# A change to a kernel

A Trainium2 kernel in raw Bass. Each change is traced through the code before it is run; then its result is given, and at the end why.

## The inputs

From the reference program:

~~~python
D_MODEL = 1024
BATCH = 1
SEQ = 1024
DEPTH = 1
CHUNK = 64
GMLP_BLOCK = 128
GMLP_WIDTH = D_MODEL
GMLP_GROUPS = 8
GMLP_GROUP_DIM = GMLP_WIDTH // GMLP_GROUPS
CONV_WIDTH = D_MODEL
CONV_K = 3
PEER_HEADS = 8
PEER_KEY_DIM = 256
PEER_HALF = PEER_KEY_DIM // 2
PEER_N_KEYS = 128
PEER_N_EXPERTS = PEER_N_KEYS * PEER_N_KEYS
PEER_TOPK = 16
PEER_TOKEN_BLOCK = 128
IN_COLS = 2 * GMLP_WIDTH + 3 * CONV_WIDTH + 2 * D_MODEL
DEEPNORM_ALPHA = (2.0 * DEPTH) ** 0.25
DEEPNORM_BETA = (8.0 * DEPTH) ** -0.25
LN_EPS = 1e-5
kernel_name = "hybrid_gmlp_shortconv_peer_deepnorm_adaln"
_drawn_inputs = setup_inputs
def setup_inputs(seed: int = 0) -> dict:
    key = jax.random.key(seed)
    ks = jax.random.split(key, 24)
    nrm = lambda k, shape, s: jax.random.normal(k, shape, jnp.float32) * s
    L, D = DEPTH, D_MODEL
    gate_bias = jnp.concatenate([jnp.zeros((2 * D,)), jnp.ones((D,))] * 2)
    return {
        "x": nrm(ks[0], (BATCH, SEQ, D), 1.0),
        "c": nrm(ks[1], (BATCH, D), 1.0),
        "w_cond": nrm(ks[2], (L, D, 6 * D), 0.5 * D ** -0.5),
        "b_cond": gate_bias[None] + nrm(ks[3], (L, 6 * D), 0.02),
        "w_in": nrm(ks[4], (L, D, IN_COLS), D ** -0.5),
        "gmlp_ln_g": 1.0 + nrm(ks[5], (L, GMLP_WIDTH), 0.05),
        "gmlp_ln_b": nrm(ks[6], (L, GMLP_WIDTH), 0.02),
        "w_spatial": nrm(ks[7], (L, GMLP_GROUPS, GMLP_BLOCK, GMLP_BLOCK), GMLP_BLOCK ** -0.5),
        "b_spatial": 1.0 + nrm(ks[8], (L, GMLP_GROUPS, GMLP_BLOCK), 0.1),
        "conv_w": nrm(ks[9], (L, CONV_K, CONV_WIDTH), CONV_K ** -0.5),
        "p_a": nrm(ks[10], (L, GMLP_WIDTH, D), DEEPNORM_BETA * GMLP_WIDTH ** -0.5),
        "p_b": nrm(ks[11], (L, CONV_WIDTH, D), DEEPNORM_BETA * CONV_WIDTH ** -0.5),
        "w_o": nrm(ks[12], (L, D, D), DEEPNORM_BETA * D ** -0.5),
        "ln1_g": 1.0 + nrm(ks[13], (L, D), 0.05),
        "ln1_b": nrm(ks[14], (L, D), 0.02),
        "w_q_peer": nrm(ks[15], (L, D, PEER_HEADS * PEER_KEY_DIM), D ** -0.5),
        "sub_keys": nrm(ks[16], (L, PEER_HEADS, 2, PEER_N_KEYS, PEER_HALF), PEER_HALF ** -0.5),
        "expert_u": nrm(ks[17], (L, PEER_N_EXPERTS, D), D ** -0.5),
        "expert_v": nrm(ks[18], (L, PEER_N_EXPERTS, D), DEEPNORM_BETA),
        "ln2_g": 1.0 + nrm(ks[19], (L, D), 0.05),
        "ln2_b": nrm(ks[20], (L, D), 0.02),
    }
def setup_inputs(seed=0):
    import zlib
    import numpy as np
    out = dict(_drawn_inputs(seed))
    spreads = {}
    factors = {'gmlp_ln_b': 4.299, 'ln2_b': 2.951}
    for name, (base, spread) in spreads.items():
        noise = np.random.default_rng([zlib.crc32(name.encode()), seed]).standard_normal(out[name].shape)
        drawn = base * np.exp(spread * noise) if base else spread * noise
        out[name] = __import__('jax').numpy.asarray(drawn.astype(out[name].dtype))
    for name, factor in factors.items():
        out[name] = (out[name] * factor).astype(out[name].dtype)
    return out
~~~

## The kernel

This version passes the check below. Parts that the changes do not touch are left out, as marked.

~~~python
from contextlib import ExitStack
import numpy as np
import concourse.bass as bass
from concourse import mybir
ALU = mybir.AluOpType
ACT = mybir.ActivationFunctionType
F32 = mybir.dt.float32
F16 = mybir.dt.float16
U32 = mybir.dt.uint32
I32 = mybir.dt.int32
AX_X = mybir.AxisListType.X
P = 128
D = 1024
S = 1024
KD = D // P
NB = S // P
GROUPS = 8
HEADS = 8
NKEYS = 128
TOPK = 16
HT = 512
UC = 256
ALPHA = 2.0 ** 0.25
EPS = 1e-5
WS = 256.0
AS = 16.0
DESCALE = 1.0 / (WS * AS)
GS = 4096.0
LOWEST = -3.0e38
NCOND = 6 * D // UC
N_V, N_CONV, N_U, N_MERGE, N_O = 4, 12, 4, 16, 4
U_V = 0
U_CONV = U_V + N_V
U_U = U_CONV + N_CONV
U_MERGE = U_U + N_U
U_O = U_MERGE + N_MERGE
U_Q = U_O + N_O
NGRP = 32
U_TAIL = U_Q + 2 * HEADS
U_SPREAD = U_TAIL + 2
N_SPREAD = 16
EARLY = (HEADS + 2 + N_SPREAD) // 2
U_VE = U_SPREAD + N_SPREAD
U_LATE = U_VE + 2 * EARLY
T_V = 0
T_CONV = T_V + 8 * N_V
T_U = T_CONV + 4 * N_CONV
T_MERGE = T_U + 4 * N_U
T_O = T_MERGE + 4 * N_MERGE
T_Q = T_O + 8 * N_O
T_TAIL = T_Q + 8 * HEADS
T_SPREAD = T_TAIL + 8
T_LATE = T_SPREAD + 4 * N_SPREAD
COND1 = 2 * D // UC
A_HT = COND1
A_COND2 = A_HT + 16
A_MIX = NCOND + 16
A_H2T = A_MIX + 16
A_IDX = A_H2T + 16
A_END = A_IDX + 6
E_CONV = 1
E_U = E_CONV + 8
E_MERGE = E_U + 4
E_END = E_MERGE + 8
def trunk_layer(nc, x, c_col, w_cond, b_cond, w_front, ln_g, ln_b, w_spat, b_spat, conv_w,
                ln1_g, ln1_b, keys_t, u_units, expert_v, ln2_g, ln2_b, out):
    with ExitStack() as ctx:
        def sb(name, shape, dt=F32):
            return ctx.enter_context(nc.sbuf_tensor(name, shape, dt))
        def sem(name):
            return ctx.enter_context(nc.semaphore(name))
# ... lines 72 to 74 left out
        h_hi = sb("h_hi", [P, KD, S], F16)
        h_lo = sb("h_lo", [P, KD, S], F16)
        R1 = sb("R1", [P, 8192])
        R2 = sb("R2", [P, 8192])
        R3 = sb("R3", [P, 8192 + 2052 + 2048 + 2048])
        par = sb("par", [P, 3, D])
        ring = sb("ring", [P, 4, HT])
        ident = sb("ident", [P, P])
        iota_i = sb("iota_i", [P, P], I32)
        iota16b = sb("iota16b", [P, P], F16)
        iota_f = sb("iota_f", [P, TOPK])
        cw = sb("cw", [P, KD, 3])
        ccol = sb("ccol", [P, KD])
# ... lines 88 to 94 left out
        unread = sb("unread", [P, 1])
        def view(region, at, n, dt=F32):
            v = region[:, at:at + n]
            return v.bitcast(dt) if dt != F32 else v
        def v3(ap, a):
            return ap.rearrange("p (a b) -> p a b", a=a)
        xt = v3(view(R1, 0, 8192), NB)
# ... lines 102 to 137 left out
        i1_all = view(R3, 10244, 1024).rearrange("p (b h k) -> p b h k", b=NB, h=HEADS)
        i2_all = view(R3, 11268, 1024).rearrange("p (b h k) -> p b h k", b=NB, h=HEADS)
        s_all = view(R3, 12292, 1024).rearrange("p (b h k) -> p b h k", b=NB, h=HEADS)
        i1_t = view(R3, 0, 1024)
        i2_t = view(R3, 1024, 1024)
        g_t = view(R3, 2048, 1024)
        glo_t = view(R3, 3072, 1024)
        g16 = view(R3, 4096, 512, F16)
        oh = view(R3, 4608, 4 * 768, F16).rearrange("p (r t c k) -> p r t c k", r=4, t=4, c=3)
        gbuf = [view(R2, 4096 * i, 4096).rearrange("p (k t) -> p k t", t=32) for i in range(2)]
        A_t = v3(view(R2, 0, 4096), 4)
        G_t = view(R2, 4096, 4096).rearrange("p (n j t) -> p n j t", n=32, j=4)
# ... lines 150 to 153 left out
        psU = [ctx.enter_context(nc.psum_tensor(f"psU{i}", [P, 512], F32)) for i in range(4)]
        psX = [ctx.enter_context(nc.psum_tensor(f"psX{i}", [P, 512], F32)) for i in range(4)]
        a_dram = nc.dram_tensor("a_dram", [EARLY, P, 4, S], F32).ap()
        mod_dram = nc.dram_tensor("mod_dram", [1, 6 * D], F32).ap()
        g_dram = nc.dram_tensor("g_dram", [NGRP, P, 32, P], F32).ap()
# ... lines 159 to 170 left out
        a_stored = [sem(f"a_stored{r}") for r in range(4)]
# ... lines 172 to 190 left out
        aux_free = sem("aux_free")
# ... lines 192 to 197 left out
        s_shift = sem("s_shift")
        s_exp = sem("s_exp")
        gate_ready = sem("gate_ready")
        oh_ready = sem("oh_ready")
        g_ready = sem("g_ready")
        g_free = sem("g_free")
        a_free = sem("a_free")
# ... lines 205 to 210 left out
        def wait(eng, s, value):
            if not isinstance(value, int) or value > 0:
                eng.wait_ge(s, value)
        def front_units(rows):
            return w_front[rows].rearrange("p k n -> p (k n)")
        @block.sync
        def _(sp):
# ... lines 218 to 238 left out
            def load_front(n, u):
                sp.wait_ge(lo_done, n - 1)
                sp.dma_start(stage[:, u, :], front_units(n)).then_inc(stage_in[u], 16)
            def load_pairs(first, last):
                with sp.Fori(first // 2, last // 2) as i:
                    for u in range(2):
                        load_front(i * 2 + u, u)
# ... lines 246 to 260 left out
            load_pairs(U_O + 2, U_O + 4)
            def load_u(n, e, p):
                sp.wait_ge(lo_done, n - 1)
                sp.dma_start(stage[:, p, :], u_units[e]).then_inc(stage_in[p], 16)
            def load_v(n, g, half):
                sp.wait_ge(lo_done, n - 1)
                sp.dma_start(stage[:, half, :].rearrange("p (j d) -> p j d", j=4),
                             expert_v[g][:, :, half * HT:half * HT + HT]).then_inc(stage_in[half], 16)
            def load_q(n, h):
                sp.wait_ge(lo_done, n - 1)
                sp.dma_start(stage[:, 0, :], front_units(h + U_Q)).then_inc(stage_in[0], 16)
            def load_gates(g):
                sp.dma_start(G_t, g_dram[g].rearrange("p n (j t) -> p n j t", j=4)).then_inc(g_in, 16)
# ... lines 274 to 277 left out
            with sp.Fori(1, HEADS) as h:
                load_q(h * 2 + U_Q, h)
                load_u(h * 2 + (U_Q + 1), h, 1)
            for k in range(5):
                load_u(U_TAIL + k, HEADS + k, k % 2)
            def spread_unit(b4, n, load):
                for b in range(2):
                    sp.wait_ge(g_free, b4 * 8 + 8 * (b + 1))
                    sp.dma_start(g_dram[:, :, b4 + b, :].rearrange("g p n -> p g n"),
                                 gbuf[b].rearrange("p (g j) t -> p g (j t)", g=NGRP)).then_inc(g_stored[b], 16)
                load(n)
            with sp.Fori(0, 6) as i:
                for u in range(2):
                    spread_unit(i * 4 + 2 * u, i * 2 + (U_SPREAD + 3 + u),
                                lambda n: load_u(n, i * 2 + (HEADS + 5 + u), (1 + u) % 2))
            spread_unit(24, U_VE - 1, lambda n: load_u(n, 2 * EARLY - 1, 1))
            spread_unit(26, U_VE, lambda n: load_v(n, 0, 0))
            spread_unit(28, U_VE + 1, lambda n: load_v(n, 0, 1))
            spread_unit(30, U_VE + 2, lambda n: load_v(n, 1, 0))
            for b in range(2):
                sp.wait_ge(g_stored[b], 16 * 16)
            for r in range(4):
                sp.wait_ge(a_stored[r], 16 * 2 * EARLY)
            sp.dma_start(A_t, a_dram[0]).then_inc(a_in, 16)
            load_gates(0)
            def next_early(c):
                sp.wait_ge(a_free, c + 1)
                sp.dma_start(A_t, a_dram[c + 1]).then_inc(a_in, 16)
                sp.wait_ge(g_used, c + 1)
                load_gates(c + 1)
                load_v(c * 2 + (U_VE + 3), c + 1, 1)
# ... lines 309 to 312 left out
            load_u(U_LATE, 2 * EARLY, 0)
            sp.wait_ge(g_used, EARLY)
            load_gates(EARLY)
            load_u(U_LATE + 1, 2 * EARLY + 1, 1)
            sp.wait_ge(sc_ready, 4 * HEADS)
            sp.dma_start(par[:, 0, :], mod_dram[0, 5 * D:6 * D].partition_broadcast(P)).then_inc(par_in, 16)
            sp.dma_start(par[:, 1, :], ln2_g.partition_broadcast(P)).then_inc(par_in, 16)
            sp.dma_start(par[:, 2, :], ln2_b.partition_broadcast(P)).then_inc(par_in, 16)
            with sp.Fori(0, NGRP - 1 - EARLY) as i:
                for half in range(2):
                    load_u(i * 4 + (U_LATE + 2 + half), i * 2 + (2 * EARLY + 2 + half), half)
                for half in range(2):
                    load_v(i * 4 + (U_LATE + 4 + half), i + EARLY, half)
                sp.wait_ge(g_used, i + (EARLY + 1))
                load_gates(i + (EARLY + 1))
            for half in range(2):
                load_v(4 * NGRP + U_Q + HEADS - 2 + half, NGRP - 1, half)
            for b in range(NB):
                sp.wait_ge(y_ready, b + 1)
                sp.dma_start(out[b * P:(b + 1) * P, :], xt[:, b, :]).then_inc(out_stored, 16)
            sp.wait_ge(out_stored, 16 * NB)
        @block.gpsimd
        def _(pool):
            pool.memset(ident[:, :], 0.0).then_inc(zeroed, 1)
            pool.wait_ge(zeroed, 1)
            pool.affine_select(out=ident[:, :], in_=ident[:, :], compare_op=ALU.not_equal, fill=1.0, base=0,
                               pattern=[[-1, P]], channel_multiplier=1).then_inc(ident_ready, 1)
            pool.iota(iota_i[:, :], pattern=[[1, P]], base=0, channel_multiplier=0).then_inc(ident_ready, 1)
            pool.wait_ge(consts_in, 16 * 5)
            pool.wait_ge(ident_ready, 2)
            pool.memset(ws_t[64:P, :, 0:64], 0.0).then_inc(mask_ready, 1)
            def store_acts(t, g, half):
                for r in range(4):
                    pool.wait_ge(tile_free, t + (r + 1))
                    pool.dma_start(a_dram[g, :, 2 * half + r // 2, (r % 2) * HT:(r % 2 + 1) * HT],
                                   ring[:, r, :]).then_inc(a_stored[r], 16)
            with pool.Fori(0, HEADS // 2) as i:
                for half in range(2):
# ... lines 351 to 360 left out
        def _(act):
            def make_hi(p, pair):
                act.wait_ge(stage_in[p], pair * 16 + 16 * (COND1 // 2 + 1))
                nc.scalar.activation(w_hi[:, p, :], stage[:, p, :], ACT.Copy, scale=WS).then_inc(hi_done, 1)
            def evacuate(t, dst, src, func=ACT.Copy, scale=DESCALE):
                act.wait_ge(tile_ready, t + 1)
                nc.scalar.activation(dst, src, func, scale=scale).then_inc(tile_free, 1)
            def root(k, blocks=slice(0, NB)):
                act.wait_ge(var_ready, k + 1)
                nc.scalar.activation(std[:, blocks], vare[:, blocks], ACT.Sqrt).then_inc(std_ready, 1)
            def feature_unit(t, dst, func=ACT.Copy, scale=DESCALE):
                for j in range(2):
                    for half in range(2):
                        evacuate(t + (2 * j + half), dst[:, j, half * HT:(half + 1) * HT],
                                 psU[2 * j + half][:, :], func, scale)
            def h_hi_tiles(first, done):
                for a in range(16):
                    k, half = a % 8, a // 8
                    act.wait_ge(aux_free, first + a + 1)
                    nc.scalar.activation(h_hi[:, k, half * HT:(half + 1) * HT], ring[:, a % 4, :],
                                         ACT.Copy).then_inc(th_ready, 1)
# ... lines 382 to 418 left out
            h_hi_tiles(A_H2T, 16)
            def early_acts(t, e):
                for r in range(4):
                    wait(act, a_stored[r], e * 16)
                    evacuate(t + r, ring[:, r, :], psU[r][:, :], ACT.Gelu_apprx_tanh)
            def heads(i):
                for q in range(2):
                    h = i * 2 + q
                    wait(act, sc_ready, i * 8 + 4 * (q - 1))
                    feature_unit(i * 16 + (T_Q + 8 * q), qb[q])
                    make_hi(0, h + (U_Q + 2) // 2)
                    wait(act, sc_used, h - 1)
                    for t in range(4):
                        act.wait_ge(sc_ready, i * 8 + (4 * q + t + 1))
                        nc.scalar.activation(sc[q][:, 2 * t:2 * t + 2, :, :].rearrange("p b h k -> p (b h k)"),
                                             psX[t][:, :], ACT.Copy).then_inc(sc_free, 1)
                    early_acts(i * 16 + (T_Q + 8 * q + 4), h)
                    make_hi(1, h + (U_Q + 2) // 2)
            heads(0)
            with act.Fori(1, HEADS // 2) as i:
                heads(i)
            early_acts(T_TAIL, HEADS)
            make_hi(0, (U_TAIL + 2) // 2)
            act.wait_ge(s_shift, 1)
            s_flat = s_all.rearrange("p b h k -> p (b h k)")
            nc.scalar.activation(s_flat, s_flat, ACT.Exp).then_inc(s_exp, 1)
            early_acts(T_TAIL + 4, HEADS + 1)
            make_hi(1, (U_TAIL + 2) // 2)
            def collect(i):
                for u in range(2):
                    e = i * 2 + (HEADS + 2 + u)
                    for r in range(4):
                        wait(act, a_stored[r], e * 16)
                        evacuate(i * 8 + (T_SPREAD + 4 * u + r), ring[:, r, :], psU[r][:, :], ACT.Gelu_apprx_tanh)
                        b = r // 2
                        if r % 2 == 0:
                            wait(act, g_stored[b], i * 32 + 16 * u)
                        for q in range(4):
                            act.wait_ge(g_ready, i * 32 + (16 * u + 4 * r + q + 1))
                            at = 16 * (r % 2) + 4 * q
                            nc.scalar.activation(gbuf[b][:, :, at:at + 4],
                                                 psX[q][:, :].rearrange("p (t k) -> p k t", t=4),
                                                 ACT.Copy, scale=1.0 / GS).then_inc(g_free, 1)
                    make_hi(u, i + (U_SPREAD + 2) // 2)
            collect(0)
            with act.Fori(1, N_SPREAD // 2) as i:
                collect(i)
            def after_v(first, c, pair):
                for half in range(2):
                    act.wait_ge(v_ready, c * 16 + 8 * (half + 1))
                    make_hi(half, pair)
            with act.Fori(0, EARLY) as c:
                after_v(0, c, c + (U_VE + 2) // 2)
            def late_acts(t, g, pair):
                act.wait_ge(a_free, g)
                for half in range(2):
                    feature_unit(t + 4 * half, A_t[:, 2 * half:2 * half + 2, :], ACT.Gelu_apprx_tanh)
                    make_hi(half, pair)
            late_acts(T_LATE, EARLY, (U_LATE + 2) // 2)
            with act.Fori(0, NGRP - 1 - EARLY) as i:
                late_acts(i * 8 + (T_LATE + 8), i + (EARLY + 1), i * 2 + (U_LATE + 4) // 2)
                after_v(0, i + EARLY, i * 2 + (U_LATE + 6) // 2)
            for b in range(NB):
                root(5 + b, slice(b, b + 1))
        @block.vector
        def _(dve):
            V = nc.vector
            count = [0]
            base = [0]
            def step(ins):
                count[0] += 1
                return ins.then_inc(dve_step, 1)
            def settle():
                dve.wait_ge(dve_step, base[0] + count[0])
            def repeat(first, last, steps, body):
                start = count[0]
                with dve.Fori(first, last) as i:
                    base[0] = i * steps + (start - first * steps)
                    count[0] = 0
                    body(i)
                    assert count[0] == steps, (body, count[0])
                base[0] = 0
                count[0] = start + steps * (last - first)
            def make_lo(n, p):
                dve.wait_ge(hi_done, n + 1)
                V.scalar_tensor_tensor(w_lo[:, p, :], stage[:, p, :], WS, w_hi[:, p, :],
                                       ALU.mult, ALU.subtract).then_inc(lo_done, 1)
            def split(hi, lo, src, scale, done):
                step(V.tensor_scalar(hi, src, scale, None, ALU.mult))
                settle()
                V.scalar_tensor_tensor(lo, src, scale, hi, ALU.mult, ALU.subtract).then_inc(done, 1)
            def statistics(src, blocks=range(NB)):
                for b in blocks:
                    for half in range(2):
                        step(V.bn_stats(stats[:, b, half, :], src[:, b, half * HT:(half + 1) * HT]))
                settle()
                aggregate(blocks, 2)
            def aggregate(blocks, parts):
                for b in blocks:
                    step(V.bn_aggr(mv[:, b, :], stats[:, b, 0:parts, :]))
                settle()
                at = slice(blocks[0], blocks[-1] + 1)
                V.tensor_scalar(vare[:, at], mv[:, at, 1], EPS, None, ALU.add).then_inc(var_ready, 1)
            def normalise(k, dst, src, done, blocks=range(NB)):
                dve.wait_ge(std_ready, k + 1)
                at = slice(blocks[0], blocks[-1] + 1)
                step(V.reciprocal(rstd[:, at], std[:, at]))
                settle()
                for b in blocks:
                    ins = V.tensor_scalar(dst[:, b, :], src[:, b, :], mv[:, b, 0:1], rstd[:, b:b + 1],
                                          ALU.subtract, ALU.mult)
                    if done is None or b != blocks[-1]:
                        step(ins)
                    else:
                        ins.then_inc(done, 1)
            def row(ap, blocks=NB):
                return ap.unsqueeze(1).to_broadcast([P, blocks, ap.shape[1]])
            def split_h(first, before, shift, scale):
                for a in range(16 + 2):
                    if a < 16:
# ... lines 539 to 541 left out
                        V.tensor_scalar(ring[:, a % 4, :], psX[a % 4][:, :], cols[:, scale, k:k + 1],
                                        cols[:, shift, k:k + 1], ALU.mult, ALU.add).then_inc(aux_free, 1)
                    if a >= 2:
                        k, half = (a - 2) % 8, (a - 2) // 8
                        dve.wait_ge(th_ready, before + a - 1)
                        at = slice(half * HT, (half + 1) * HT)
                        V.tensor_tensor(h_lo[:, k, at], ring[:, (a - 2) % 4, :], h_hi[:, k, at],
                                        ALU.subtract).then_inc(h_split, 1)
            def columns(kind, start):
                settle()
                step(V.tensor_tensor(diag, mod[:, start * D:(start + 2) * D].rearrange("p (a b) -> p a b", b=P),
                                     ident[:, :].unsqueeze(1).to_broadcast([P, 2 * KD, P]), ALU.mult))
                settle()
                step(V.tensor_reduce(cols[:, kind:kind + 2, :].rearrange("p a k -> p (a k)"), diag, AX_X, ALU.add))
                settle()
                step(V.tensor_scalar(cols[:, kind, :], cols[:, kind, :], AS, None, ALU.mult))
                step(V.tensor_scalar(cols[:, kind + 1, :], cols[:, kind + 1, :], 1.0, AS, ALU.add, ALU.mult))
                settle()
            def cond_rows(u, a):
                dve.wait_ge(aux_ready, a + 1)
                part = mod[:, u * UC:(u + 1) * UC]
                V.tensor_tensor(part, psX[a % 4][:, 0:UC], part, ALU.add).then_inc(aux_free, 1)
            dve.wait_ge(ident_ready, 2)
            step(V.tensor_copy(iota16b[:, :], iota_i[:, :]))
            step(V.tensor_copy(iota_f[:, :], iota_i[:, 0:TOPK]))
            V.memset(evA[:, :, 0:2], 0.0).then_inc(ev_free, 1)
            dve.wait_ge(tanh_c, 1)
# ... lines 569 to 571 left out
            settle()
            V.tensor_copy(crep, cth[:, :].unsqueeze(2).to_broadcast([P, KD, P])).then_inc(crep_ready, 1)
            dve.wait_ge(x_in, 16)
            statistics(xt)
            normalise(0, xt, xt, norm_ready)
            dve.wait_ge(b_cond_in[0], 16)
            for u in range(COND1):
                cond_rows(u, u)
            dve.wait_ge(aux_free, COND1)
            columns(0, 0)
            split_h(A_HT, 0, 0, 1)
# ... lines 583 to 609 left out
                    def weight(j, tap):
                        return cw[:, bass.ds(qc + j, 1), tap:tap + 1].rearrange("p a b -> p (a b)")
# ... lines 612 to 690 left out
            def alone():
                V.memset(unread[:, :], 0.0)
# ... lines 693 to 725 left out
                    def slot(dst):
                        return dst[:, :, bass.ds(h, 1), :].rearrange("p b h k -> p b (h k)")
# ... lines 728 to 749 left out
            step(V.tensor_copy(rsum, s3[:, :, 0]))
            settle()
            V.tensor_tensor(s3, s3, rsum.unsqueeze(2).to_broadcast(rows3), ALU.subtract).then_inc(s_shift, 1)
            dve.wait_ge(s_exp, 1)
            step(V.tensor_reduce(rsum, s3, AX_X, ALU.add))
            settle()
            step(V.reciprocal(rinv, rsum))
            settle()
            V.tensor_tensor(s3, s3, rinv.unsqueeze(2).to_broadcast(rows3), ALU.mult).then_inc(gate_ready, 1)
            make_lo(U_SPREAD, 0)
            for a in range(6):
                kind, half = a // 2, a % 2
                at = slice(half * HT, (half + 1) * HT)
                dve.wait_ge(aux_ready, A_IDX + a + 1)
                if kind < 2:
                    V.tensor_copy((i1_t, i2_t)[kind][:, at], psX[a % 4][:, :]).then_inc(aux_free, 1)
                else:
                    V.tensor_scalar(g_t[:, at], psX[a % 4][:, :], GS, None, ALU.mult).then_inc(aux_free, 1)
            dve.wait_ge(aux_free, A_END)
            step(V.tensor_copy(g16, g_t))
            settle()
            step(V.tensor_tensor(glo_t, g_t, g16, ALU.subtract))
            settle()
            def onehots(i):
                for u in range(2):
                    for q in range(16):
                        if q == 4:
                            make_lo(i * 2 + (U_SPREAD + u + 1), (u + 1) % 2)
                        wait(dve, g_ready, i * 32 + (16 * u + q - 3))
                        for t in range(4):
                            def col(a):
                                return a[:, bass.ds(i * 128 + (64 * u + 4 * q + t), 1)]
                            V.tensor_scalar(oh[:, q % 4, t, 0, :], iota16b[:, :], col(i1_t), None, ALU.is_equal)
                            V.tensor_scalar(oh[:, q % 4, t, 1, :], iota16b[:, :], col(i2_t), col(g_t),
                                            ALU.is_equal, ALU.mult)
                            ins = V.tensor_scalar(oh[:, q % 4, t, 2, :], iota16b[:, :], col(i2_t), col(glo_t),
                                                  ALU.is_equal, ALU.mult)
                        ins.then_inc(oh_ready, 1)
            onehots(0)
            with dve.Fori(1, N_SPREAD // 2) as i:
                onehots(i)
            dve.wait_ge(g_ready, 256)
            step(V.memset(R3[:, 4096:4096 + 8192], 0.0))
            make_lo(U_VE + 1, 1)
            settle()
            def coefficients(g, p):
                def product(j):
                    if j == 0:
                        dve.wait_ge(g_in, g * 16 + 16)
                    a = A_t[:, j, :].rearrange("p (n t) -> p n t", n=32)
                    ins = V.scalar_tensor_tensor(a, a, AS, G_t[:, :, j, :], ALU.mult, ALU.mult)
                    if j < 3:
                        step(ins)
                    else:
                        ins.then_inc(g_used, 1)
                def hi():
                    dve.wait_ge(g_used, g + 1)
                    settle()
                    step(V.tensor_scalar(c_hi[p], A_t, 1.0, None, ALU.mult))
                def lo():
                    settle()
                    V.tensor_tensor(c_lo[p], A_t, c_hi[p], ALU.subtract).then_inc(a_free, 1)
                return [lambda j=j: product(j) for j in range(4)] + [hi, lo]
            def gather_out(c, n, between=()):
                between = list(between)
                for half in range(2):
                    for b in range(NB):
                        dve.wait_ge(v_ready, c * 16 + (8 * half + b + 1))
                        dst = acc[:, b, half * HT:(half + 1) * HT]
                        V.tensor_tensor(dst, psX[b % 4][:, :], dst, ALU.add).then_inc(v_free, 1)
                        if between:
                            between.pop(0)()
                    make_lo(n + half, half)
            def early(g, p):
                def start():
                    dve.wait_ge(a_in, g * 16 + 32)
                pieces = coefficients(g + 1, 1 - p)
                first = pieces[0]
                pieces[0] = lambda: (start(), first())
                gather_out(g, g * 2 + (U_VE + 2), pieces)
            def late(g, p, n, t):
                dve.wait_ge(tile_free, t)
                for piece in coefficients(g, p):
                    piece()
                make_lo(n, 0)
                make_lo(n + 1, 1)
                gather_out(g, n + 2)
            dve.wait_ge(a_in, 16)
            for piece in coefficients(0, 0):
                piece()
            def early_pair(i):
                for p in range(2):
                    early(i * 2 + p, p)
            repeat(0, (EARLY - 1) // 2, 8, early_pair)
# ... lines 844 to 846 left out
            def late_pair(i):
                for k in range(2):
                    late(i * 2 + (EARLY + k), (EARLY + k) % 2, i * 8 + (U_LATE + 4 + 4 * k),
                         i * 16 + (T_LATE + 8 * (k + 1)))
            repeat(0, (NGRP - 1 - EARLY) // 2, 8, late_pair)
            dve.wait_ge(tile_free, T_LATE + 8 * (NGRP - EARLY))
            for piece in coefficients(NGRP - 1, (NGRP - 1) % 2):
                piece()
            dve.wait_ge(par_in, 16 * 6)
            def finish(b):
                normalise(5 + b, xt, xt, y_norm, range(b, b + 1))
            for half in range(2):
                for b in range(NB):
                    dve.wait_ge(v_ready, 16 * (NGRP - 1) + 8 * half + b + 1)
                    dst = acc[:, b, half * HT:(half + 1) * HT]
                    V.tensor_tensor(dst, psX[b % 4][:, :], dst, ALU.add).then_inc(v_free, 1)
                    if half:
                        dve.wait_ge(v_free, 16 * (NGRP - 1) + 8 * half + b + 1)
                        step(V.scalar_tensor_tensor(acc[:, b, :], acc[:, b, :], DESCALE, par[:, 0, :], ALU.mult, ALU.mult))
                        settle()
# ... lines 867 to 873 left out
        def _(pe):
            mm = nc.tensor.matmul
            def aux_tile(a):
                wait(pe, aux_free, a - 3)
                return psX[a % 4]
            def product(ps, lhs, rhs, chunks):
                n = len(chunks)
                for s, k in enumerate(chunks):
                    mm(ps, lhs[0](k), rhs[0](k), start=(s == 0), stop=False)
                    mm(ps, lhs[0](k), rhs[1](k), start=False, stop=False)
                    last = mm(ps, lhs[1](k), rhs[0](k), start=False, stop=(s == n - 1))
                return last
            def w_unit(p, columns):
                return [w[:, p, :].rearrange("p (k n) -> p k n", n=columns) for w in (w_hi, w_lo)]
            def feature_unit(n, p, t, hi, lo, between=None):
                pe.wait_ge(lo_done, n + 1)
                w = w_unit(p, UC)
                for j in range(2):
                    for half in range(2):
                        r = 2 * j + half
                        wait(pe, tile_free, t + (r - 3))
                        product(psU[r][:, :],
                                [lambda k, s=s: w[s][:, k, j * P:(j + 1) * P] for s in range(2)],
                                [lambda k, s=s: (hi, lo)[s][:, k, half * HT:(half + 1) * HT] for s in range(2)],
                                range(KD)).then_inc(tile_ready, 1)
                        if between:
                            between(r)
            def token_unit(n, p, t, hi, lo):
                pe.wait_ge(lo_done, n + 1)
                w = w_unit(p, UC)
                for b in range(NB):
                    wait(pe, tile_free, t + (b - 3))
                    product(psU[b % 4][:, 0:UC],
                            [lambda k, s=s: (hi, lo)[s][:, k, b * P:(b + 1) * P] for s in range(2)],
                            [lambda k, s=s: w[s][:, k, :] for s in range(2)],
                            range(KD)).then_inc(tile_ready, 1)
            def transposes(first, src, half):
                for k in range(KD):
                    ps = aux_tile(first + 8 * half + k)
                    for b in range(4):
                        ins = nc.tensor.transpose(ps[:, b * P:(b + 1) * P], src[:, 4 * half + b, k * P:(k + 1) * P],
                                                  ident[:, :])
                    ins.then_inc(aux_ready, 1)
            def cond_unit(w, a):
                w = w.rearrange("p (k n) -> p k n", k=KD)
                ps = aux_tile(a)
                for k in range(KD):
                    ins = mm(ps[:, 0:UC], crep[:, k, :], w[:, k, :], start=(k == 0), stop=(k == KD - 1))
                ins.then_inc(aux_ready, 1)
# ... lines 923 to 963 left out
            def heads(i):
                for q in range(2):
                    feature_unit(i * 4 + (U_Q + 2 * q), 0, i * 16 + (T_Q + 8 * q), h_hi, h_lo)
                    pe.wait_ge(tile_free, i * 16 + (T_Q + 8 * q + 4))
                    for t in range(4):
                        wait(pe, sc_free, i * 8 + (4 * (q - 1) + t + 1))
                        for m in range(4):
                            b, half = 2 * t + m // 2, m % 2
                            keys = keys_sb[:, bass.ds(i * 4 + (2 * q + half), 1), :].rearrange("p a k -> p (a k)")
                            ins = mm(psX[t][:, m * P:(m + 1) * P], qb[q][:, half, b * P:(b + 1) * P], keys,
                                     start=True, stop=True)
                        ins.then_inc(sc_ready, 1)
                    feature_unit(i * 4 + (U_Q + 2 * q + 1), 1, i * 16 + (T_Q + 8 * q + 4), h_hi, h_lo)
            heads(0)
            with pe.Fori(1, HEADS // 2) as i:
                heads(i)
            for p in range(2):
                feature_unit(U_TAIL + p, p, T_TAIL + 4 * p, h_hi, h_lo)
            pe.wait_ge(gate_ready, 1)
            pe.wait_ge(sc_free, 4 * HEADS)
            for a in range(6):
                kind, half = a // 2, a % 2
                ps = aux_tile(A_IDX + a)
                src = (i1_all, i2_all, s_all)[kind].rearrange("p b h k -> p b (h k)")
                for b in range(4):
                    ins = nc.tensor.transpose(ps[:, b * P:(b + 1) * P], src[:, 4 * half + b, :], ident[:, :])
                ins.then_inc(aux_ready, 1)
            pe.wait_ge(aux_free, A_END)
            def spread(i):
                for u in range(2):
                    def gates(r):
                        for q in range(4):
                            at = 16 * u + 4 * r + q
                            wait(pe, g_free, i * 32 + (at - 3))
                            pe.wait_ge(oh_ready, i * 32 + (at + 1))
                            for t in range(4):
                                mm(psX[q][:, t * P:(t + 1) * P], oh[:, q, t, 0, :], oh[:, q, t, 1, :],
                                   start=True, stop=False)
                                ins = mm(psX[q][:, t * P:(t + 1) * P], oh[:, q, t, 0, :], oh[:, q, t, 2, :],
                                         start=False, stop=True)
                            ins.then_inc(g_ready, 1)
                    feature_unit(i * 2 + (U_SPREAD + u), u, i * 8 + (T_SPREAD + 4 * u), h_hi, h_lo, gates)
            spread(0)
            with pe.Fori(1, N_SPREAD // 2) as i:
                spread(i)
            pe.wait_ge(g_free, 256)
            def expert_out(n, c, p, first=False):
                pe.wait_ge(a_free, c + 1)
                for half in range(2):
                    pe.wait_ge(lo_done, n + (half + 1))
                    w = w_unit(half, HT)
                    for b in range(NB):
                        if not (first and half == 0 and b < 4):
                            pe.wait_ge(v_free, c * 16 + (8 * half + b - 3))
                        product(psX[b % 4][:, :],
                                [lambda k, s=s: (c_hi, c_lo)[s][p][:, k, b * P:(b + 1) * P] for s in range(2)],
                                [lambda k, s=s: w[s][:, k, :] for s in range(2)],
                                range(4)).then_inc(v_ready, 1)
            def expert_in(n, t):
                for half in range(2):
                    feature_unit(n + half, half, t + 4 * half, h_hi, h_lo)
# ... lines 1025 to 1030 left out
                for k in range(2):
                    expert_in(i * 8 + (U_LATE + 2 + 4 * k), i * 16 + (T_LATE + 8 * (k + 1)))
                    expert_out(i * 8 + (U_LATE + 4 + 4 * k), i * 2 + (EARLY + k), (EARLY + k) % 2)
            expert_out(4 * NGRP + U_Q + HEADS - 2, NGRP - 1, (NGRP - 1) % 2)
def _unit_columns(w):
    return w.reshape(KD, P, -1, UC).transpose(2, 1, 0, 3)
def kernel(**inputs):
    import concourse.bacc as _bacc
    from concourse.bass_utils import run_bass_kernel_spmd as _run
    a = {k: np.asarray(v) for k, v in inputs.items()}
    w_in = _unit_columns(a["w_in"][0])
    part = {name: w_in[4 * i:4 * i + 4] for i, name in enumerate(("u", "v", "gB", "gC", "z", "ga", "gb"))}
    pa, pb = _unit_columns(a["p_a"][0]), _unit_columns(a["p_b"][0])
    order = list(part["v"])
    for q in range(4):
        order += [part["z"][q], part["gC"][q], part["gB"][q]]
    order += list(part["u"])
    for q in range(4):
        order += [pa[q], part["ga"][q], pb[q], part["gb"][q]]
    order += list(_unit_columns(a["w_o"][0])) + list(_unit_columns(a["w_q_peer"][0]))
    arrays = {
        "x": a["x"][0],
        "c_col": a["c"].reshape(KD, P).T,
        "w_cond": _unit_columns(a["w_cond"][0]).reshape(NCOND, P, 2048),
        "b_cond": a["b_cond"][0],
        "w_front": np.stack(order),
        "ln_g": a["gmlp_ln_g"][0],
        "ln_b": a["gmlp_ln_b"][0],
        "w_spat": a["w_spatial"][0].transpose(2, 0, 1),
        "b_spat": a["b_spatial"][0].reshape(-1),
        "conv_w": a["conv_w"][0].reshape(3, KD, P).transpose(2, 1, 0),
        "ln1_g": a["ln1_g"][0],
        "ln1_b": a["ln1_b"][0],
        "keys_t": a["sub_keys"][0].reshape(2 * HEADS, NKEYS, P).transpose(2, 0, 1),
        "u_units": a["expert_u"][0].reshape(P, NGRP, 2, 2, KD, P).transpose(1, 2, 5, 4, 3, 0).reshape(2 * NGRP, P, 2048),
        "expert_v": a["expert_v"][0],
        "ln2_g": a["ln2_g"][0],
        "ln2_b": a["ln2_b"][0],
    }
    nc = _bacc.Bacc("TRN2", target_bir_lowering=False, num_devices=1)
    arrays = {"in_" + k: np.ascontiguousarray(v) for k, v in arrays.items()}
    args = [nc.dram_tensor(k, v.shape, mybir.dt.from_np(v.dtype), kind="ExternalInput").ap() for k, v in arrays.items()]
    names = [k[3:] for k in arrays]
    args[names.index("expert_v")] = args[names.index("expert_v")].rearrange("(p g j) d -> g p j d", p=P, j=4)
    out = nc.dram_tensor("out", (S, D), F32, kind="ExternalOutput").ap()
    trunk_layer(nc, *args, out)
    r = _run(nc, [arrays], core_ids=[0])
    return r.results[0]["out"].reshape(1, S, D)
~~~

## The check

Each version is built for the chip and then run in the instruction-level simulator with its race detector on. The run must end, and the outputs must be finite and agree with the reference within bounds. A version can fail by a data race, a semaphore race, a deadlock, NaN or inf, wrong values, a read of memory that it has not written, or a refusal by the build. The simulator fills memory that was never written with NaN and refuses most reads of bytes that still belong to an earlier tile.

## Change 1, to the kernel above

~~~diff
--- before.py
+++ after.py
@@ -36,11 +36,12 @@
 U_O = U_MERGE + N_MERGE
 U_Q = U_O + N_O
 NGRP = 32
+N_TAIL, N_SPREAD, N_POST = 4, 16, 2
 U_TAIL = U_Q + 2 * HEADS
-U_SPREAD = U_TAIL + 2
-N_SPREAD = 16
-EARLY = (HEADS + 2 + N_SPREAD) // 2
-U_VE = U_SPREAD + N_SPREAD
+U_SPREAD = U_TAIL + N_TAIL
+U_POST = U_SPREAD + N_SPREAD
+EARLY = (HEADS + N_TAIL + N_SPREAD + N_POST) // 2
+U_VE = U_POST + N_POST
 U_LATE = U_VE + 2 * EARLY
 T_V = 0
 T_CONV = T_V + 8 * N_V
@@ -49,8 +50,10 @@
 T_O = T_MERGE + 4 * N_MERGE
 T_Q = T_O + 8 * N_O
 T_TAIL = T_Q + 8 * HEADS
-T_SPREAD = T_TAIL + 8
-T_LATE = T_SPREAD + 4 * N_SPREAD
+T_SPREAD = T_TAIL + 4 * N_TAIL
+T_POST = T_SPREAD + 4 * N_SPREAD
+T_LATE = T_POST + 4 * N_POST
+U_LAST = U_LATE + 2 + 4 * (NGRP - 1 - EARLY)
 COND1 = 2 * D // UC
 A_HT = COND1
 A_COND2 = A_HT + 16
@@ -81,7 +84,6 @@
         ring = sb("ring", [P, 4, HT])
         ident = sb("ident", [P, P])
         iota_i = sb("iota_i", [P, P], I32)
-        iota16b = sb("iota16b", [P, P], F16)
         iota_f = sb("iota_f", [P, TOPK])
         cw = sb("cw", [P, KD, 3])
         ccol = sb("ccol", [P, KD])
@@ -138,12 +140,12 @@
         i1_all = view(R3, 10244, 1024).rearrange("p (b h k) -> p b h k", b=NB, h=HEADS)
         i2_all = view(R3, 11268, 1024).rearrange("p (b h k) -> p b h k", b=NB, h=HEADS)
         s_all = view(R3, 12292, 1024).rearrange("p (b h k) -> p b h k", b=NB, h=HEADS)
-        i1_t = view(R3, 0, 1024)
-        i2_t = view(R3, 1024, 1024)
+        keys_t16 = v3(view(R3, 0, 1024, F16), 2)
+        gates16 = v3(view(R3, 1024, 1024, F16), 2)
         g_t = view(R3, 2048, 1024)
-        glo_t = view(R3, 3072, 1024)
-        g16 = view(R3, 4096, 512, F16)
-        oh = view(R3, 4608, 4 * 768, F16).rearrange("p (r t c k) -> p r t c k", r=4, t=4, c=3)
+        iota_k4 = v3(view(R3, 3072, 256, F16), P)
+        oh_keys = view(R3, 3328, 4 * 512, F16).rearrange("p (r c k t) -> p r c k t", r=4, c=2, t=4)
+        oh_gate = view(R3, 5376, 4 * 512, F16).rearrange("p (r c k t) -> p r c k t", r=4, c=2, t=4)
         gbuf = [view(R2, 4096 * i, 4096).rearrange("p (k t) -> p k t", t=32) for i in range(2)]
         A_t = v3(view(R2, 0, 4096), 4)
         G_t = view(R2, 4096, 4096).rearrange("p (n j t) -> p n j t", n=32, j=4)
@@ -198,6 +200,7 @@
         s_shift = sem("s_shift")
         s_exp = sem("s_exp")
         gate_ready = sem("gate_ready")
+        oh_keys_ready = sem("oh_keys_ready")
         oh_ready = sem("oh_ready")
         g_ready = sem("g_ready")
         g_free = sem("g_free")
@@ -278,7 +281,7 @@
             with sp.Fori(1, HEADS) as h:
                 load_q(h * 2 + U_Q, h)
                 load_u(h * 2 + (U_Q + 1), h, 1)
-            for k in range(5):
+            for k in range(N_TAIL + 3):
                 load_u(U_TAIL + k, HEADS + k, k % 2)
             def spread_unit(b4, n, load):
                 for b in range(2):
@@ -289,17 +292,20 @@
             with sp.Fori(0, 6) as i:
                 for u in range(2):
                     spread_unit(i * 4 + 2 * u, i * 2 + (U_SPREAD + 3 + u),
-                                lambda n: load_u(n, i * 2 + (HEADS + 5 + u), (1 + u) % 2))
-            spread_unit(24, U_VE - 1, lambda n: load_u(n, 2 * EARLY - 1, 1))
-            spread_unit(26, U_VE, lambda n: load_v(n, 0, 0))
-            spread_unit(28, U_VE + 1, lambda n: load_v(n, 0, 1))
-            spread_unit(30, U_VE + 2, lambda n: load_v(n, 1, 0))
+                                lambda n: load_u(n, i * 2 + (HEADS + N_TAIL + 3 + u), (1 + u) % 2))
+            for k in range(3):
+                spread_unit(24 + 2 * k, U_POST - 1 + k, lambda n: load_u(n, 2 * EARLY - 3 + k, (1 + k) % 2))
+            spread_unit(30, U_VE, lambda n: load_v(n, 0, 0))
             for b in range(2):
                 sp.wait_ge(g_stored[b], 16 * 16)
             for r in range(4):
-                sp.wait_ge(a_stored[r], 16 * 2 * EARLY)
+                sp.wait_ge(a_stored[r], 16 * 2)
             sp.dma_start(A_t, a_dram[0]).then_inc(a_in, 16)
             load_gates(0)
+            load_v(U_VE + 1, 0, 1)
+            load_v(U_VE + 2, 1, 0)
+            for r in range(4):
+                sp.wait_ge(a_stored[r], 16 * 2 * EARLY)
             def next_early(c):
                 sp.wait_ge(a_free, c + 1)
                 sp.dma_start(A_t, a_dram[c + 1]).then_inc(a_in, 16)
@@ -326,7 +332,7 @@
                 sp.wait_ge(g_used, i + (EARLY + 1))
                 load_gates(i + (EARLY + 1))
             for half in range(2):
-                load_v(4 * NGRP + U_Q + HEADS - 2 + half, NGRP - 1, half)
+                load_v(U_LAST + half, NGRP - 1, half)
             for b in range(NB):
                 sp.wait_ge(y_ready, b + 1)
                 sp.dma_start(out[b * P:(b + 1) * P, :], xt[:, b, :]).then_inc(out_stored, 16)
@@ -437,16 +443,18 @@
             heads(0)
             with act.Fori(1, HEADS // 2) as i:
                 heads(i)
-            early_acts(T_TAIL, HEADS)
-            make_hi(0, (U_TAIL + 2) // 2)
+            for k in range(2):
+                early_acts(T_TAIL + 4 * k, HEADS + k)
+                make_hi(k, (U_TAIL + 2) // 2)
             act.wait_ge(s_shift, 1)
             s_flat = s_all.rearrange("p b h k -> p (b h k)")
             nc.scalar.activation(s_flat, s_flat, ACT.Exp).then_inc(s_exp, 1)
-            early_acts(T_TAIL + 4, HEADS + 1)
-            make_hi(1, (U_TAIL + 2) // 2)
+            for k in range(2, N_TAIL):
+                early_acts(T_TAIL + 4 * k, HEADS + k)
+                make_hi(k % 2, (U_TAIL + k + 2) // 2)
             def collect(i):
                 for u in range(2):
-                    e = i * 2 + (HEADS + 2 + u)
+                    e = i * 2 + (HEADS + N_TAIL + u)
                     for r in range(4):
                         wait(act, a_stored[r], e * 16)
                         evacuate(i * 8 + (T_SPREAD + 4 * u + r), ring[:, r, :], psU[r][:, :], ACT.Gelu_apprx_tanh)
@@ -463,12 +471,15 @@
             collect(0)
             with act.Fori(1, N_SPREAD // 2) as i:
                 collect(i)
-            def after_v(first, c, pair):
+            for k in range(N_POST):
+                early_acts(T_POST + 4 * k, HEADS + N_TAIL + N_SPREAD + k)
+                make_hi(k, (U_POST + 2) // 2)
+            def after_v(c, pair):
                 for half in range(2):
                     act.wait_ge(v_ready, c * 16 + 8 * (half + 1))
                     make_hi(half, pair)
             with act.Fori(0, EARLY) as c:
-                after_v(0, c, c + (U_VE + 2) // 2)
+                after_v(c, c + (U_VE + 2) // 2)
             def late_acts(t, g, pair):
                 act.wait_ge(a_free, g)
                 for half in range(2):
@@ -477,7 +488,7 @@
             late_acts(T_LATE, EARLY, (U_LATE + 2) // 2)
             with act.Fori(0, NGRP - 1 - EARLY) as i:
                 late_acts(i * 8 + (T_LATE + 8), i + (EARLY + 1), i * 2 + (U_LATE + 4) // 2)
-                after_v(0, i + EARLY, i * 2 + (U_LATE + 6) // 2)
+                after_v(i + EARLY, i * 2 + (U_LATE + 6) // 2)
             for b in range(NB):
                 root(5 + b, slice(b, b + 1))
         @block.vector
@@ -562,7 +573,6 @@
                 part = mod[:, u * UC:(u + 1) * UC]
                 V.tensor_tensor(part, psX[a % 4][:, 0:UC], part, ALU.add).then_inc(aux_free, 1)
             dve.wait_ge(ident_ready, 2)
-            step(V.tensor_copy(iota16b[:, :], iota_i[:, :]))
             step(V.tensor_copy(iota_f[:, :], iota_i[:, 0:TOPK]))
             V.memset(evA[:, :, 0:2], 0.0).then_inc(ev_free, 1)
             dve.wait_ge(tanh_c, 1)
@@ -750,6 +760,8 @@
             step(V.tensor_copy(rsum, s3[:, :, 0]))
             settle()
             V.tensor_tensor(s3, s3, rsum.unsqueeze(2).to_broadcast(rows3), ALU.subtract).then_inc(s_shift, 1)
+            for k in range(2):
+                make_lo(U_TAIL + 2 + k, k)
             dve.wait_ge(s_exp, 1)
             step(V.tensor_reduce(rsum, s3, AX_X, ALU.add))
             settle()
@@ -757,41 +769,47 @@
             settle()
             V.tensor_tensor(s3, s3, rinv.unsqueeze(2).to_broadcast(rows3), ALU.mult).then_inc(gate_ready, 1)
             make_lo(U_SPREAD, 0)
+            step(V.tensor_copy(iota_k4, iota_i[:, :].unsqueeze(2).to_broadcast([P, P, 4])))
             for a in range(6):
                 kind, half = a // 2, a % 2
                 at = slice(half * HT, (half + 1) * HT)
                 dve.wait_ge(aux_ready, A_IDX + a + 1)
                 if kind < 2:
-                    V.tensor_copy((i1_t, i2_t)[kind][:, at], psX[a % 4][:, :]).then_inc(aux_free, 1)
+                    V.tensor_copy(keys_t16[:, kind, at], psX[a % 4][:, :]).then_inc(aux_free, 1)
                 else:
                     V.tensor_scalar(g_t[:, at], psX[a % 4][:, :], GS, None, ALU.mult).then_inc(aux_free, 1)
             dve.wait_ge(aux_free, A_END)
-            step(V.tensor_copy(g16, g_t))
-            settle()
-            step(V.tensor_tensor(glo_t, g_t, g16, ALU.subtract))
+            step(V.tensor_copy(gates16[:, 0, :], g_t))
+            settle()
+            step(V.tensor_tensor(gates16[:, 1, :], g_t, gates16[:, 0, :], ALU.subtract))
             settle()
             def onehots(i):
+                def tokens(src, u, q):
+                    at = src[:, :, bass.ds(i * 128 + (64 * u + 4 * q), 4)]
+                    return at.unsqueeze(2).to_broadcast([P, 2, P, 4])
+                def gate(u, q):
+                    dve.wait_ge(oh_keys_ready, i * 32 + (16 * u + q + 1))
+                    both = oh_keys[:, q % 4, 1:2, :, :].to_broadcast([P, 2, P, 4])
+                    V.tensor_tensor(oh_gate[:, q % 4, :, :, :], both, tokens(gates16, u, q), ALU.mult).then_inc(oh_ready, 1)
                 for u in range(2):
                     for q in range(16):
                         if q == 4:
                             make_lo(i * 2 + (U_SPREAD + u + 1), (u + 1) % 2)
                         wait(dve, g_ready, i * 32 + (16 * u + q - 3))
-                        for t in range(4):
-                            def col(a):
-                                return a[:, bass.ds(i * 128 + (64 * u + 4 * q + t), 1)]
-                            V.tensor_scalar(oh[:, q % 4, t, 0, :], iota16b[:, :], col(i1_t), None, ALU.is_equal)
-                            V.tensor_scalar(oh[:, q % 4, t, 1, :], iota16b[:, :], col(i2_t), col(g_t),
-                                            ALU.is_equal, ALU.mult)
-                            ins = V.tensor_scalar(oh[:, q % 4, t, 2, :], iota16b[:, :], col(i2_t), col(glo_t),
-                                                  ALU.is_equal, ALU.mult)
-                        ins.then_inc(oh_ready, 1)
+                        keys = iota_k4.unsqueeze(1).to_broadcast([P, 2, P, 4])
+                        V.tensor_tensor(oh_keys[:, q % 4, :, :, :], keys, tokens(keys_t16, u, q),
+                                        ALU.is_equal).then_inc(oh_keys_ready, 1)
+                        if q:
+                            gate(u, q - 1)
+                    gate(u, 15)
             onehots(0)
             with dve.Fori(1, N_SPREAD // 2) as i:
                 onehots(i)
+            make_lo(U_POST + 1, 1)
             dve.wait_ge(g_ready, 256)
             step(V.memset(R3[:, 4096:4096 + 8192], 0.0))
-            make_lo(U_VE + 1, 1)
-            settle()
+            settle()
+            make_lo(U_VE, 0)
             def coefficients(g, p):
                 def product(j):
                     if j == 0:
@@ -837,6 +855,7 @@
             dve.wait_ge(a_in, 16)
             for piece in coefficients(0, 0):
                 piece()
+            make_lo(U_VE + 1, 1)
             def early_pair(i):
                 for p in range(2):
                     early(i * 2 + p, p)
@@ -977,8 +996,8 @@
             heads(0)
             with pe.Fori(1, HEADS // 2) as i:
                 heads(i)
-            for p in range(2):
-                feature_unit(U_TAIL + p, p, T_TAIL + 4 * p, h_hi, h_lo)
+            for k in range(N_TAIL - 1):
+                feature_unit(U_TAIL + k, k % 2, T_TAIL + 4 * k, h_hi, h_lo)
             pe.wait_ge(gate_ready, 1)
             pe.wait_ge(sc_free, 4 * HEADS)
             for a in range(6):
@@ -988,6 +1007,7 @@
                 for b in range(4):
                     ins = nc.tensor.transpose(ps[:, b * P:(b + 1) * P], src[:, 4 * half + b, :], ident[:, :])
                 ins.then_inc(aux_ready, 1)
+            feature_unit(U_SPREAD - 1, 1, T_SPREAD - 4, h_hi, h_lo)
             pe.wait_ge(aux_free, A_END)
             def spread(i):
                 for u in range(2):
@@ -997,15 +1017,16 @@
                             wait(pe, g_free, i * 32 + (at - 3))
                             pe.wait_ge(oh_ready, i * 32 + (at + 1))
                             for t in range(4):
-                                mm(psX[q][:, t * P:(t + 1) * P], oh[:, q, t, 0, :], oh[:, q, t, 1, :],
-                                   start=True, stop=False)
-                                ins = mm(psX[q][:, t * P:(t + 1) * P], oh[:, q, t, 0, :], oh[:, q, t, 2, :],
-                                         start=False, stop=True)
+                                for c in range(2):
+                                    ins = mm(psX[q][:, t * P:(t + 1) * P], oh_keys[:, q, 0, :, t],
+                                             oh_gate[:, q, c, :, t], start=(c == 0), stop=(c == 1))
                             ins.then_inc(g_ready, 1)
                     feature_unit(i * 2 + (U_SPREAD + u), u, i * 8 + (T_SPREAD + 4 * u), h_hi, h_lo, gates)
             spread(0)
             with pe.Fori(1, N_SPREAD // 2) as i:
                 spread(i)
+            for k in range(N_POST):
+                feature_unit(U_POST + k, k, T_POST + 4 * k, h_hi, h_lo)
             pe.wait_ge(g_free, 256)
             def expert_out(n, c, p, first=False):
                 pe.wait_ge(a_free, c + 1)
@@ -1031,7 +1052,7 @@
                 for k in range(2):
                     expert_in(i * 8 + (U_LATE + 2 + 4 * k), i * 16 + (T_LATE + 8 * (k + 1)))
                     expert_out(i * 8 + (U_LATE + 4 + 4 * k), i * 2 + (EARLY + k), (EARLY + k) % 2)
-            expert_out(4 * NGRP + U_Q + HEADS - 2, NGRP - 1, (NGRP - 1) % 2)
+            expert_out(U_LAST, NGRP - 1, (NGRP - 1) % 2)
 def _unit_columns(w):
     return w.reshape(KD, P, -1, UC).transpose(2, 1, 0, 3)
 def kernel(**inputs):
~~~

### Trace

1. Hunks in order.
- Constants: N_TAIL=4, N_SPREAD=16, N_POST=2. U_TAIL=56, U_SPREAD=60, U_POST=76, EARLY=15, U_VE=78, U_LATE=108, U_LAST=174. T_POST is new.
- `iota16b` removed.
- R3 views: `keys_t16`, `gates16`, `iota_k4`, `oh_keys`, `oh_gate` replace `i1_t`, `i2_t`, `glo_t`, `g16`, `oh`.
- Semaphore `oh_keys_ready` added.
- sync: tail loads become seven, spread loads are renumbered, and a_dram[0] is read after only 32 of `a_stored`.
- act: four tail units, then spread, then two post units.
- vector: two `make_lo` before `s_exp`, broadcast one-hots, moved `make_lo`s.
- tensor: three tail units, transposes, the fourth tail unit, strided one-hot matmuls, post units.

2. Bytes of R3, in fp32 words. `keys_t16` is 0–1024 (2048 halves, 2×1024), `gates16` 1024–2048, `g_t` 2048–3072. `iota_k4` is 3072–3328 (512 halves, 128×4). `oh_keys` is 3328–5376 (4096 halves, 4·2·128·4) and `oh_gate` 5376–7424. None overlap, and `i1_all` starts at 10244.

3. Does the early `iota_k4` write hit a live reader? It follows `gate_ready` and `make_lo(U_SPREAD, 0)` on vector. The views in lines 102–137 are left out. Score matmuls were consumed through `sc_ready` and `sc_free` before the ranks ended, and vector's earlier stepped work was settled before the softmax normalisation. The printed lines show no live reader. Its own completion is covered by the `settle()` after the gate copy.

4. Numbering of `make_hi`, where unit = 2·pair + p. Heads end at 56 and 57. The first tail loop gives pair 29: units 58, 59. Then k=2 gives 30 (unit 60) and k=3 gives 61//2=30 (unit 61). `collect(0)` gives pair 31 (62, 63) and `collect(7)` pair 38 (76, 77). Post gives 39 (78, 79). `after_v` gives 40..54, ending at 108, 109. `late_acts` takes 55 (110, 111). No gap or repeat.

5. Loads. `range(7)` gives units 56–62, e=8–14. The spread loop runs from n=63, e=15, slot 1 to n=74, e=26, slot 0. Three more give n=75, 76, 77, e=27, 28, 29, slots 1, 0, 1. Then V units 78, 79, 80. Each n−e is 48, as at U_TAIL, and every slot matches the parity. At the end, 4·15+112+1=173 and U_LAST=174, while `2*EARLY+2+half` reaches 63 of 64. The numbering closes.

6. `make_lo` order. Units through 57 come in left-out lines, before the printed softmax. Then 58, 59, 60; one-hots at q=4 give 61 to 76 (i=7, u=1: 14+60+2=76); then 77, 78, 79; `gather_out` starts at 80. Sequential, so `lo_done` thresholds mean the right units.

7. Can the tail deadlock? Scalar evacuates units 56 and 57 and makes 58, 59 before `s_shift`; vector needs only those `hi_done` values to make 58, 59 before `s_exp`. Tensor unit 58 needs `lo_done` 59, available then. Scalar's Exp needs neither 58's result nor the transposes. `make_lo(60)` needs unit 58 evacuated, which does not need `gate_ready`. Transpose a=4 needs one `aux_free`, given after `make_lo(60)`. Unit 59 follows the transposes, its lo already made. No cycle.

8. Can the delayed gate starve tensor? At q=4 vector waits `g_ready` 1; gates 0–2 are already issued, and gate 0 suffices. In general q waits for tile q−4, whose gate went out at q−3. `gate(u, 15)` flushes before u changes. At u=1, q=0 the threshold is 13 against 16 issued. At i=7, u=1, q=15 it is 252; gate 14 of that run follows. The final `g_ready` reaches 256.

9. One-hot hazards. `gate` waits `oh_keys_ready` at i·32+16u+q+1, one increment per q. That closes the same-engine read-after-write, where the Trainium skill's Vector page warns that the automatic DRAIN after each op is not enough. Tensor waits `oh_ready`, set by the gate after the key wait, so it covers both buffers. Slot q%4 is rewritten only after `g_ready` for q−4.

10. Operand shapes. The token operand is [P,2,4] broadcast to [P,2,128,4]: steps 1024, 0, 1 over three free dimensions. The scalar-operand page gives tensor_tensor three 3-D patterns. Partition is a separate count by the SBUF page, so three fit. All operands are fp16 in SBUF; indices through 127 are exact in fp16.

11. Values. lhs is `oh_keys[:, q, 0, :, t]`, the i1 one-hot; rhs is the i2 one-hot times the high gate, then the low gate. Element step 4 stays in the partition's row. Each t finishes its start/stop pair before the next start clears the bank's bits, so no partial sum is lost. `gates16[:, 1, :]` rounds the same remainder to fp16 that the old multiply rounded on output. Numerics match.

12. Is `a_stored[r] >= 32` enough for a_dram[0]? Scalar waits `a_stored[r]` e·16 before refilling `ring[r]`, so each semaphore has one store in flight. 32 means e=0 and 1, exactly group 0. Later groups are read only after 16·30. `g_stored` is waited to 256 before A_t and G_t overwrite `gbuf`. The rest of pool's store loop (lines 351–360) is left out; its coverage to e=29 is not visible, though tile and e numbering stay contiguous.

13. The post section. Tensor units 76, 77 use psU; vector can run coefficients(0) during unit 77. Placement of c_hi and c_lo is left out; no printed overlap with ring, stage or h exists. Load 80 waits for lo 78, which waits for unit 76's evacuation. Load 79 waits for lo 77. DMAs for A_t and gates are issued before both. Vector's `make_lo(79)` needs hi 79, after unit 77. The next group's A_t and gate loads wait for all stores, which need no later load. No cycle.

14. The accumulator memset waits `g_ready` 256, after all one-hot reads, and is settled before gathering. EARLY stays odd: early pairs cover 0–13, and 16 late groups divide by two, so parity agrees.

15. No fault follows from the printed lines. The riskiest access is the gate multiply's read of fresh `oh_keys`, closed by `dve.wait_ge(oh_keys_ready, ...)`; the remaining doubt lies in left-out pool stores and coefficient buffers. The forecast is that the version passes.

Verdict before the run: it passes the check (chance of passing: 80 in 100).

### Result

The version passed the check.

## Why change 1 passed

A near version deadlocked:

~~~text
DeadlockException: Deadlock detected!
simulate(): machine quiescent with 37 timeline(s) still parked — deadlock:
  core 0 I-12362: parked on SemWait { wait: SyncWait { sync_type: semaphore, id: 137, ant_name: Some("lo_done"), wait_mode: sem_ge_imm, wait_value: Some(176), wait_reg: None }, receive_overhead_ns: 12 }
  core 0 I-1900: parked on SemWait { wait: SyncWait { sync_type: semaphore, id: 129, ant_name: Some("var_ready"), wait_mode: sem_ge_imm, wait_value: Some(6), wait_reg: None }, receive_overhead_ns: 8 }
[cut]
~~~

From that version to this one:

~~~diff
--- before.py
+++ after.py
@@ -761,4 +761,6 @@
             settle()
             V.tensor_tensor(s3, s3, rsum.unsqueeze(2).to_broadcast(rows3), ALU.subtract).then_inc(s_shift, 1)
+            for k in range(2):
+                make_lo(U_TAIL + 2 + k, k)
             dve.wait_ge(s_exp, 1)
             step(V.tensor_reduce(rsum, s3, AX_X, ALU.add))
@@ -767,6 +769,5 @@
             settle()
             V.tensor_tensor(s3, s3, rinv.unsqueeze(2).to_broadcast(rows3), ALU.mult).then_inc(gate_ready, 1)
-            for k in range(2, N_TAIL):
-                make_lo(U_TAIL + k + 1, (k + 1) % 2)
+            make_lo(U_SPREAD, 0)
             step(V.tensor_copy(iota_k4, iota_i[:, :].unsqueeze(2).to_broadcast([P, P, 4])))
             for a in range(6):
~~~

The riskiest bookkeeping is one `make_lo` per weight unit. By the code, `make_lo(n, p)` waits `hi_done >= n + 1` but adds only one to `lo_done`. Every printed load and product of a weight unit waits on that total.

In the passing version units 58 and 59 come from `make_lo(U_TAIL + 2 + k, k)`, 60 from `make_lo(U_SPREAD, 0)`, 61 to 76 from the one-hot loops, then 77, 78 and 79. The tail then ends at `U_LAST + 1 = 175`. That gives 176 increments, exactly what `expert_out(U_LAST, ...)` needs at half 1: 174 + 2.

The near version had `for k in range(2, N_TAIL): make_lo(U_TAIL + k + 1, (k + 1) % 2)`: units 59 and 60 only. Unit 58 has no call, so the total ends at 175. The deficit does not stop the run at once: the wait for unit n is met by the increment of unit n+1. Only the last has no successor, matching the message's `lo_done` wait for 176. The `var_ready` wait for 6 is `root(5)`, whose statistic needs the final outputs.

The move ahead of `s_exp` is likely not what cures it: both positions look free of a cycle; that split is not run.

On a chip. No chip run of this version is shown, and a pass in the simulator leaves that open.

The trace in hindsight. The forecast was right. Steps 4 to 6 decided it: the units of loads, `make_hi` and `make_lo` run without gap or repeat, and U_LAST = 174 agrees with the last load numbers. Step 7 closes the tail's ordering. 

Step 6 put units through 57 in left-out lines; the passing run and the near version's shortfall of exactly one fit that. Step 3 (earlier readers of R3), step 12 (the rest of the pool stores) and step 13 (placement of `c_hi` and `c_lo`) rested on left-out lines; the pass settles them for the simulator only.

To carry over. When a change renumbers a pipeline whose semaphore counts units, list every producing call by unit number and compare the total with the last wait; a skipped unit can lag by one and stall only at the end.
